# A change to a kernel

A Trainium2 kernel in Tile for eight cores. Each change is traced through the code before it is run; then its result is given, and at the end why.

## The inputs

From the reference program:

~~~python
D_MODEL = 1024
BATCH = 1
SEQ = 512
DEPTH = 1
N_MEM = 256
D_MIX = D_MODEL
D_HGRN = D_MIX // 2
D_POOL = D_MIX - D_HGRN
HGRN_HEADS = 4
HGRN_HEAD_DIM = D_HGRN // HGRN_HEADS
CHUNK = 64
POOL_WINDOWS = (2, 4, 8, 16)
POOL_GROUPS = len(POOL_WINDOWS)
POOL_GROUP_DIM = D_POOL // POOL_GROUPS
D_IN_PROJ = 4 * D_HGRN + D_POOL
D_FF = ((8 * D_MODEL // 3 + 255) // 256) * 256
XA_HEADS = 4
XA_HEAD_DIM = D_MODEL // XA_HEADS
ALPHA = (2.0 * DEPTH) ** 0.25
BETA = (8.0 * DEPTH) ** -0.25
LN_EPS = 1e-5
RMS_EPS = 1e-6
kernel_name = "hymba_hgrn2_pool_macaron_deepnorm"
_drawn_inputs = setup_float32
def setup_float32(seed: int = 0) -> dict:
    key = jax.random.key(0)
    ks = jax.random.split(key, 26)
    L = DEPTH
    nrm = lambda k, shape, scale: jax.random.normal(k, shape, jnp.float32) * scale
    return {
        "x": nrm(ks[0], (BATCH, SEQ, D_MODEL), 1.0),
        "mem": nrm(ks[1], (BATCH, N_MEM, D_MODEL), 1.0),
        "w_ffn1_in": nrm(ks[2], (L, D_MODEL, 2 * D_FF), D_MODEL ** -0.5),
        "w_ffn1_out": nrm(ks[3], (L, D_FF, D_MODEL), BETA * D_FF ** -0.5),
        "ln1_g": 1.0 + nrm(ks[4], (L, D_MODEL), 0.02),
        "ln1_b": nrm(ks[5], (L, D_MODEL), 0.02),
        "w_mix_in": nrm(ks[6], (L, D_MODEL, D_IN_PROJ), D_MODEL ** -0.5),
        "hgrn_lb": nrm(ks[7], (L + 1, D_HGRN), 0.5),
        "hgrn_gnorm": 1.0 + nrm(ks[8], (L, HGRN_HEAD_DIM), 0.02),
        "pool_w": nrm(ks[9], (L, POOL_GROUPS, POOL_GROUP_DIM, POOL_GROUP_DIM), POOL_GROUP_DIM ** -0.5),
        "pool_scale": 1.0 + nrm(ks[10], (L, D_POOL), 0.1),
        "w_mix_out": nrm(ks[11], (L, D_MIX, D_MODEL), BETA * D_MIX ** -0.5),
        "ln2_g": 1.0 + nrm(ks[12], (L, D_MODEL), 0.02),
        "ln2_b": nrm(ks[13], (L, D_MODEL), 0.02),
        "xa_wq": nrm(ks[14], (L, D_MODEL, D_MODEL), D_MODEL ** -0.5),
        "xa_wk": nrm(ks[15], (L, D_MODEL, D_MODEL), D_MODEL ** -0.5),
        "xa_wv": nrm(ks[16], (L, D_MODEL, D_MODEL), BETA * D_MODEL ** -0.5),
        "xa_wo": nrm(ks[17], (L, D_MODEL, D_MODEL), BETA * D_MODEL ** -0.5),
        "ln3_g": 1.0 + nrm(ks[18], (L, D_MODEL), 0.02),
        "ln3_b": nrm(ks[19], (L, D_MODEL), 0.02),
        "w_ffn2_in": nrm(ks[20], (L, D_MODEL, 2 * D_FF), D_MODEL ** -0.5),
        "w_ffn2_out": nrm(ks[21], (L, D_FF, D_MODEL), BETA * D_FF ** -0.5),
        "ln4_g": 1.0 + nrm(ks[22], (L, D_MODEL), 0.02),
        "ln4_b": nrm(ks[23], (L, D_MODEL), 0.02),
    }
def setup_float32(seed=0):
    import zlib
    import numpy as np
    out = dict(_drawn_inputs(seed))
    spreads = {}
    factors = {'ln1_g': 2.789,
     'hgrn_lb': 5.199,
     'hgrn_gnorm': 22.901,
     'ln2_g': 2.862,
     'ln2_b': 2.712,
     'ln3_g': 2.884,
     'ln3_b': 2.806,
     'ln4_g': 7.951,
     'ln4_b': 8.21,
     'pool_scale': 3.48}
    for name, (base, spread) in spreads.items():
        noise = np.random.default_rng([zlib.crc32(name.encode()), seed]).standard_normal(out[name].shape)
        drawn = base * np.exp(spread * noise) if base else spread * noise
        out[name] = __import__('jax').numpy.asarray(drawn.astype(out[name].dtype))
    for name, factor in factors.items():
        out[name] = (out[name] * factor).astype(out[name].dtype)
    return out
def setup_inputs():
    return {k: jnp.asarray(v).astype(jnp.bfloat16) for k, v in setup_float32(0).items()}
~~~

## The kernel

This version passes the check below. Parts that the changes do not touch are left out, as marked.

~~~python
import numpy as np
import ml_dtypes
import concourse.bass as bass
from concourse import mybir
F32 = mybir.dt.float32
BF = mybir.dt.bfloat16
ACT = mybir.ActivationFunctionType
ALU = mybir.AluOpType
AX = mybir.AxisListType
G8 = [list(range(8))]
ALPHA = 2.0 ** 0.25
KT = [(0, 128), (128, 128), (256, 96)]
SMALL = [8, 4, 2, 1]
ROWS = 80
def input_shard_spec():
    c = ("core_a", "core_b", "hbm")
    h = ("core_a", "core_b")
    return {
        "w_ffn1_out": (None, c, None),
        "w_ffn2_out": (None, c, None),
        "hgrn_lb": (None, h),
        "pool_scale": (None, h),
        "pool_w": (None, h, None, None),
        "xa_wk": (None, None, h),
        "xa_wv": (None, None, h),
    }
def _level(n, m):
    s = np.arange(n)[:, None]
    t = np.arange(n)[None, :]
    tb = t % (2 * m)
    base = t - tb
    ref = base + m - 1
    fwd = (tb >= m) & (s > ref) & (s <= t)
    bwd = (tb < m) & (s > t) & (s <= ref)
    return (fwd | bwd).astype(np.float32)
def bc(ap, dim, n):
    shape = list(ap.shape)
    shape[dim] = n
    return ap.broadcast_to(shape)
def _tables():
    i = np.arange(128)
    s, t = i[:, None], i[None, :]
    ident = (s == t).astype(np.float32)
# ... lines 44 to 59 left out
    for r in range(8):
        g, th = r // 2, r % 2
        w = 2 ** (g + 1)
        def band(tile, off):
            tt = np.arange(128)[None, :] + 128 * tile
            ss = np.arange(128)[:, None] + 128 * (tile + off)
            b = ((tt - ss >= 0) & (tt - ss < w) & (ss >= 0)) / np.minimum(tt + 1, w)
            if off == 0:
                b = b - (tt == ss)
            return b.astype(np.float32)
        o = 2 * th
        flag = np.full((128, 128), float(th), np.float32)
        per.append(np.concatenate([band(o, 0), band(o, -1), band(o + 1, 0), band(o + 1, -1), flag], 1))
    per = np.stack(per).astype(ml_dtypes.bfloat16)
    return const, per
def kernel(tc, ins, outs):
    nc = tc.nc
# ... lines 77 to 79 left out
    NCONST = const_np.shape[1]
    ET = mybir.EngineType
# ... lines 82 to 86 left out
    ):
        def bank(shape=(128, 512), dt=F32):
            return ps.tile(list(shape), dt, tag="bank", name="bank")
        def mm(out, l, r, start, stop):
            return nc.tensor.matmul(out, l, r, start=start, stop=stop)
        def hold(later, earlier):
            tc.add_manual_dep(later.ins, earlier.ins.name,
                              mybir.DependencyInfo(mybir.DependencyClass.Sync, mybir.DependencyReason.DATA),
                              reason="keep the queue free for the exchanges")
        wz = sb.tile([128, 512], BF, name="wz")
        nc.vector.memset(wz[:], 0.0)
        pid_v = nc.vector.partition_id()
        pid_p = nc.tensor.partition_id()
        th = pid_p % 2
        scratch = ps1.tile([128, 512], F32, name="scratch")
        def warm(cols):
            while cols > 0:
                n = min(cols, 512)
                mm(scratch[:, 0:n], wz[:, 0:128], wz[:, 0:n], True, True)
                cols -= n
        load = nc.sync.dma_start
        const = sb.tile([128, NCONST], BF, name="const")
        nc.gpsimd.dma_start(out=const[:, 0:128], in_=const_d[:, 0:128])
        xbuf = sb.tile([128, 8, 1024], BF, name="xbuf", tag="xbuf")
        x_sb = [xbuf[:, t, :] for t in range(4)]
        xT = xbuf[:, 4:8, :].rearrange("p a b -> p (a b)").rearrange("p (k t) -> p k t", k=8)
        def load_x(t):
            load(out=x_sb[t], in_=ins["x"][0, 128 * t : 128 * t + 128, :])
        W = {}
        def alloc_w(i):
            W[i] = (sb.tile([128, 8, 352], BF, name=f"wg{i}", tag="wg"), sb.tile([128, 8, 352], BF, name=f"wu{i}", tag="wu"),
                    sb.tile([128, 3, 1024], BF, name=f"wo{i}", tag="wo"))
        alloc_w(1)
        def load_gu(i, k, n):
            wv = ins[f"w_ffn{i}_in"][0].rearrange("(k p) c -> p k c", p=128)
            return [load(out=W[i][q][:, k : k + n, :], in_=wv[:, k : k + n, bass.ds(pid_s * 352 + 2816 * q, 352)])
                    for q in range(2)]
        def load_wo(i):
            wo = ins[f"w_ffn{i}_out"]
            return [load(out=W[i][2][:, 0:2, :], in_=wo[0, 0:256, :].rearrange("(k p) c -> p k c", p=128)),
                    load(out=W[i][2][0:96, 2, :], in_=wo[0, 256:352, :])]
        load_x(0)
        load_x(1)
        pid_s = nc.sync.partition_id()
        load_gu(1, 0, 2)
        load_x(2)
# ... lines 133 to 138 left out
        vec = sb.tile([ROWS, 128], BF, name="vec")
# ... lines 140 to 144 left out
        lbb = sb.tile([128, 2, 128], BF, name="lbb")
        for j in range(2):
            nc.gpsimd.dma_start(out=lbb[:, j, :], in_=bc(ins["hgrn_lb"][j : j + 1, :], 0, 128))
        wmix = sb.tile([128, 8, 8, 128], BF, name="wmix", tag="wmix")
        mv = ins["w_mix_in"][0].rearrange("(k p) c -> p k c", p=128)
        def load_mix(n):
            b = [1, 2, 4, 0, 3][n]
            return load(out=wmix[:, :, n, :], in_=mv[:, :, bass.ds((pid_s // 2) * 128 + b * 512, 128)])
        wk = sb.tile([128, 8, 256], BF, name="wk")
        wv_ = sb.tile([128, 8, 256], BF, name="wv")
        def load_xa(w, n):
            return load(out=w[:], in_=ins[n][0].rearrange("(k p) c -> p k c", p=128))
        mem_sb = sb.tile([128, 1024], BF, name="mem_sb")
        per = sb.tile([128, 640], BF, name="per")
        poolw = sb.tile([128, 128], BF, name="poolw")
        wmo = sb.tile([128, 2, 1024], BF, name="wmo")
        def cst(i, n=1):
            return const[:, i * 128 : (i + n) * 128]
        ident, ones, mean_m, hmean_m, prefix, suffix = (cst(i) for i in range(6))
        masks = const[:, 13 * 128 : 13 * 128 + 160]
        blk = const[:, 13 * 128 + 160 : 13 * 128 + 288]
        eps5 = sb.tile([128, 2], F32, name="eps5")
# ... lines 167 to 169 left out
        def transpose_x(ts):
            for k in (0, 4):
                for t in ts:
                    pt = bank((128, 4, 128), BF)
                    for i in range(4):
                        nc.tensor.transpose(pt[:, i, :], x_sb[t][:, (k + i) * 128 : (k + i + 1) * 128], ident)
                    copy = nc.vector.tensor_copy if t % 2 == 0 else nc.scalar.copy
                    copy(xT[:, k : k + 4, t * 128 : (t + 1) * 128], pt[:])
        cols = sb.tile([128, ROWS], F32, name="cols")
        MB = {(n, c): 4 for n in (1, 2, 4) for c in range(2)}
        zrecv = {}
        for key_, w in MB.items():
            F = 16 if key_[0] == 2 else 32
            zrecv[key_] = [sb.tile([128, 8, w, F], BF, name=f"zr{key_[0]}_{key_[1]}_{j}") for j in range(8 // w)]
        hg1 = sb.tile([128, 2, 8, 256], BF, name="hg1")
        hg3 = [sb.tile([128, 8, 256], BF, name=f"hg3_{j}") for j in range(2)]
        kv = sb.tile([128, 8, 512], BF, name="kv")
        og = [sb.tile([64, 8, 512], BF, name=f"og{j}") for j in range(2)]
        shared = [t[:] for z in zrecv.values() for t in z] + [hg1[:]] + [t[:] for t in hg3] + [kv[:]]
        shared += [t[:] for t in og]
        NS = sum(len(z) for z in zrecv.values()) + 4 + 1 + 2 + 2
        with tc.collective(replica_groups=G8, shared_outs=shared, sems=NS) as cc:
            sem = iter(cc.sems)
            def exchange(dst, src, **kw):
                s = next(sem)
                inc = cc.remote_dma_broadcast_einops(dst, src, remote_sem=s, **kw)
                cc.wait_inc(s, inc, acquire=[dst])
            def scatter(key_, j, cuts):
                w = MB[key_]
                F = 16 if key_[0] == 2 else 32
                snd = sb.tile([128, 8, w, F], BF, name=f"zs{key_[0]}_{key_[1]}_{j}", tag=f"zs{w}_{F}_{j}")
                r = None
                for src, m0 in cuts:
                    m = src.shape[1]
                    dst = snd[:, :, m0 : m0 + m, :]
                    if len(src.shape) == 5:
                        dst = dst.rearrange("p s m (a u) -> p m s a u", a=2)
                    else:
                        dst = dst.rearrange("p s m u -> p m s u")
                    r = nc.scalar.copy(dst, src)
                exchange(zrecv[key_][j][:], snd[:], rearrange="R p S m f -> S p R m f")
                return r
            def newton(y, v, t):
                I32 = mybir.dt.int32
                nc.vector.tensor_scalar(out=t.bitcast(I32), in0=v.bitcast(I32), scalar1=1, scalar2=None,
                                        op0=ALU.logical_shift_right)
                nc.vector.tensor_scalar(out=y.bitcast(I32), in0=t.bitcast(I32), scalar1=-1.0,
                                        scalar2=float(0x5F3759DF), op0=ALU.mult, op1=ALU.add)
                for _ in range(2):
                    nc.vector.tensor_tensor(t, y, y, ALU.mult)
                    nc.vector.scalar_tensor_tensor(out=t, in0=t, scalar=-0.5, in1=v, op0=ALU.mult, op1=ALU.mult)
                    nc.vector.scalar_tensor_tensor(out=y, in0=t, scalar=1.5, in1=y, op0=ALU.add, op1=ALU.mult)
            def reduce_ln(n, c, resid, scale, ah=None, on_act=True):
                pair = n == 2
                zr, w = zrecv[(n, c)], MB[(n, c)]
                zz = sb.tile([128, 8, 2, 32], BF, name=f"zz{n}{c}", tag=f"zz{c}")
                for j in range(8 // w):
                    acc = bank((128, w, 32))
                    ms = slice(w * j, w * j + w)
                    for hf in range(2 if pair else 1):
                        rs = list(range(hf, 8, 2)) if pair else list(range(8))
                        dst = acc[:, :, 16 * hf : 16 * hf + 16] if pair else acc[:]
                        for i, r in enumerate(rs):
                            mm(dst, ident, zr[j][:, r, :, :], i == 0, i == len(rs) - 1)
                    zo, ai, ri = zz[:, ms, 0, :], acc[:], resid[:, ms]
                    if len(resid.shape) == 4:
                        zo, ai = (t.rearrange("p k (a u) -> p k a u", a=2) for t in (zo, ai))
                    nc.vector.scalar_tensor_tensor(out=zo, in0=ai, scalar=scale, in1=ri, op0=ALU.mult, op1=ALU.add)
                    nc.scalar.square(zz[:, ms, 1, :], zz[:, ms, 0, :])
                    if j < 8 // w - 1:
                        yield
                yield
                st = bank((128, 2, 32))
                for k in range(8):
                    mm(st[:].rearrange("p a u -> p (a u)"), mean_m, zz[:, k].rearrange("p a u -> p (a u)"),
                       k == 0, k == 7)
                s4 = sb.tile([128, 4, 32], F32, name=f"s4_{n}{c}", tag=f"s4{c}")
                zc = sb.tile([128, 8, 32], F32, name=f"zc{n}{c}", tag=f"zc{c}")
                hn = hn2[:, :, 32 * c : 32 * c + 32] if pair else sb.tile([128, 8, 32], BF, name=f"hn{n}{c}", tag=f"hn{c}")
                hns[(n, c)] = hn
                g = bc(cols[:, 16 * (n - 1) : 16 * (n - 1) + 8].unsqueeze(2), 2, 32)
                b = bc(cols[:, 16 * (n - 1) + 8 : 16 * n].unsqueeze(2), 2, 32)
                nc.scalar.square(s4[:, 0, :], st[:, 0, :])
                nc.vector.tensor_tensor(s4[:, 1, :], st[:, 1, :], s4[:, 0, :], ALU.subtract)
                y = s4[:, 2, :]
                last = None
                if on_act:
                    nc.vector.tensor_scalar(out=s4[:, 1, :], in0=s4[:, 1, :], scalar1=0.0, scalar2=None, op0=ALU.max)
                    nc.scalar.activation(y, s4[:, 1, :], ACT.Ln, bias=eps5[:, 0:1])
                    last = nc.scalar.activation(y, y, ACT.Exp, scale=-0.5)
                else:
                    nc.vector.tensor_scalar(out=s4[:, 1, :], in0=s4[:, 1, :], scalar1=0.0, scalar2=1e-5,
                                            op0=ALU.max, op1=ALU.add)
                    newton(y, s4[:, 1, :], s4[:, 3, :])
                if pair:
                    yield
                nc.vector.tensor_tensor(zc[:], zz[:, :, 0, :], bc(st[:, 0, :].unsqueeze(1), 1, 8), ALU.subtract)
                nc.vector.tensor_tensor(zc[:], zc[:], g, ALU.mult)
                yield
                np_ = 2 if n == 1 else 1
                for p in range(np_):
                    kw = 8 // np_
                    sl = slice(kw * p, kw * p + kw)
                    nc.vector.tensor_tensor(zc[:, sl, :], zc[:, sl, :], bc(y.unsqueeze(1), 1, kw), ALU.mult)
                    nc.vector.tensor_tensor(hn[:, sl, :], zc[:, sl, :], b[:, sl, :], ALU.add)
                    if n == 1:
                        dst = hg1[:, c, sl, :].rearrange("p k (j r u) -> p (k j) r u", j=2, u=16)
                        src = hn[:, sl, :].rearrange("p k (j u) -> p (k j) u", j=2)
                        exchange(dst, src, repeat="R p q u -> S p q R u")
                yield
                if n == 1:
                    nc.vector.tensor_scalar(out=ah, in0=hn[:], scalar1=ALPHA, scalar2=None, op0=ALU.mult)
            acts, hns = {}, {}
            hn2 = sb.tile([128, 8, 64], BF, name="hn2")
            def gate(n, c, i, m, g, u):
                a, sg = acts[(n, c)]
                r = nc.scalar.activation(sg[0:m, i, :], g, ACT.Silu)
                nc.vector.tensor_tensor(a[0:m, i, :], sg[0:m, i, :], u, ALU.mult)
                return r
            def alloc_act(n, c):
                acts[(n, c)] = (sb.tile([128, 3, 256], BF, name=f"act{n}{c}", tag=f"act{c}"),
                                sb.tile([128, 3, 256], BF, name=f"sg{n}{c}", tag=f"sg{c}"))
            def gate_up_k(n, c, mov):
                wg, wu, _ = W[min(n, 2)]
                alloc_act(n, c)
                pg = [bank((128, 256)) for _ in KT]
                pu = [bank((128, 256)) for _ in KT]
                for k in range(8):
                    for i, (c0, m) in enumerate(KT):
                        mm(pg[i][0:m, :], wg[:, k, c0 : c0 + m], mov(k), k == 0, k == 7)
                        mm(pu[i][0:m, :], wu[:, k, c0 : c0 + m], mov(k), k == 0, k == 7)
                for i, (c0, m) in enumerate(KT):
                    gate(n, c, i, m, pg[i][0:m, :], pu[i][0:m, :])
            def gate_up_i(n, c, i, mov):
                if i == 0:
                    alloc_act(n, c)
                c0, m = KT[i]
                p = bank((128, 2, 256))
                for q, w in enumerate(W[min(n, 2)][0:2]):
                    for k in range(8):
                        r = mov(k)
                        o = p[0:m, q, :]
                        if len(r.shape) == 3:
                            o = o.rearrange("p (r x) -> p r x", r=8)
                        mm(o, w[:, k, c0 : c0 + m], r, k == 0, k == 7)
                return gate(n, c, i, m, p[0:m, 0, :], p[0:m, 1, :])
            def down(n, c, hooks={}):
                wo = W[min(n, 2)][2]
                a = acts[(n, c)][0]
                w = MB[(n, c)]
                r = None
                for j in range(8 // w):
                    cuts = []
                    for mt in range(w * j, w * j + w):
                        if mt % 2 == 0:
                            po = bank((128, 2, 256))
                        for i, (c0, m) in enumerate(KT):
                            mm(po[:, mt % 2, :], wo[0:m, i, mt * 128 : (mt + 1) * 128], a[0:m, i, :], i == 0, i == 2)
                        if mt % 2:
                            o = po[:]
                            o = (o.rearrange("p m (j s u) -> p m s j u", j=2, u=16) if n == 1 else
                                 o.rearrange("p m (s x) -> p m s x", s=8))
                            cuts.append((o, mt - 1 - w * j))
                        if mt in hooks:
                            hooks[mt]()
                    r = scatter((n, c), j, cuts)
                return r
            def out_proj(n, c, w, act):
                for j in range(2):
                    po = bank((128, 4, 128))
                    for q in range(4):
                        mt = 4 * j + q
                        for i in range(2):
                            mm(po[:, q, :], w[:, i, mt * 128 : (mt + 1) * 128], act[i], i == 0, i == 1)
                    o = po[:].rearrange("p m (s u) -> p m s u", u=16)
                    r = scatter((n, c), j, [(o, 0)])
                return r
            def xmov(hf):
                return lambda k: xT[:, k, 256 * hf : 256 * hf + 256]
            load(out=mem_sb[:], in_=ins["mem"][0, bass.ds((pid_s % 2) * 128, 128), :])
            load_xa(wk, "xa_wk")
            load_mix(0)
            load_mix(1)
            EX = sb.tile([128, 4, 8, 128], BF, name="E")
            E, QL = EX[:, 0:2], EX[:, 2:4, 0:7]
            KL = sb.tile([128, 2, 8, 128], BF, name="KL")
            nc.vector.memset(QL[:, :, 0:3, :], 0.0)
            nc.vector.memset(KL[:, :, 0:3, :], 0.0)
            warm(2560)
            transpose_x((0, 1))
            gate_up_k(1, 0, xmov(0))
            transpose_x((2, 3))
            gate_up_i(1, 1, 0, xmov(1))
            hold1 = down(1, 0)
            hold(load_mix(2), hold1)
            load_xa(wv_, "xa_wv")
# ... lines 366 to 369 left out
            memT = sb.tile([128, 8, 128], BF, name="memT")
            pt = bank((128, 8, 128), BF)
            for k in range(8):
                nc.tensor.transpose(pt[:, k, :], mem_sb[:, k * 128 : (k + 1) * 128], ident)
            nc.vector.tensor_copy(memT[:, 0:4, :], pt[:, 0:4, :])
            nc.scalar.copy(memT[:, 4:8, :], pt[:, 4:8, :])
            gate_up_i(1, 1, 1, xmov(1))
            h0 = sb.tile([128, 8, 2, 32], BF, name="h0")
            for hf in range(2):
# ... lines 379 to 383 left out
            pv = bank((128, ROWS), BF)
            nc.tensor.transpose(pv[:, 0:68], vec[0:68, :], ident[0:68, 0:68])
            nc.vector.tensor_copy(cols[:, 0:68], pv[:, 0:68])
            ah1 = sb.tile([128, 8, 2, 2, 16], BF, name="ah1")
            ah2 = sb.tile([128, 8, 64], BF, name="ah2")
            ah3 = [sb.tile([128, 8, 32], BF, name=f"ah3{c}") for c in range(2)]
            lbt = sb.tile([128, 3, 128], F32, name="lbt")
            lb2 = bc(lbt[:, 1, :].unsqueeze(1), 1, 2)
            olb2 = bc(lbt[:, 2, :].unsqueeze(1), 1, 2)
            nc.vector.tensor_tensor(lbt[:, 0, :], lbb[:, 1, :], lbb[:, 0, :], ALU.subtract)
            nc.vector.tensor_scalar(out=lbt[:, 0, :], in0=lbt[:, 0, :], scalar1=40.0, scalar2=None, op0=ALU.min)
            def own(k, t0=0, nt=256):
                return hg1[:, bass.ds(th, 1), k, t0 : t0 + nt].rearrange("p h t -> p (h t)")
            def prev(k, t0=0, nt=256):
                return hg1[:, 0, k, t0 : t0 + nt]
            e = sb.tile([128, 4, 128], F32, name="e")
            l2 = sb.tile([128, 4, 128], F32, name="l2")
            la = sb.tile([128, 4, 128], F32, name="la")
            kk = sb.tile([128, 4, 128], F32, name="kk")
            lf = sb.tile([128, 4, 128], BF, name="lf")
            key = sb.tile([128, 4, 128], BF, name="key")
            iv = sb.tile([128, 4, 256], BF, name="iv")
            def forget_mm(p):
                src = own if p else prev
                pf = bank((128, 2, 128))
                for t in range(2):
                    for k in range(8):
                        mm(pf[:, t, :], src(k, 128 * t, 128), wmix[:, k, 0, :], k == 0, k == 7)
                return pf
            def forget_log(p, pf):
                sl = slice(2 * p, 2 * p + 2)
                first = nc.scalar.activation(e[:, sl, :], pf[:], ACT.Exp, scale=-1.0)
                nc.vector.tensor_scalar(out=e[:, sl, :], in0=e[:, sl, :], scalar1=1e18, scalar2=None, op0=ALU.min)
                nc.scalar.activation(l2[:, sl, :], e[:, sl, :], ACT.Ln, bias=1.0)
                nc.vector.tensor_tensor(la[:, sl, :], e[:, sl, :], lb2, ALU.mult)
                nc.scalar.activation(la[:, sl, :], la[:, sl, :], ACT.Ln, bias=1.0)
                nc.vector.tensor_tensor(kk[:, sl, :], e[:, sl, :], olb2, ALU.mult)
                nc.vector.tensor_tensor(lf[:, sl, :], la[:, sl, :], l2[:, sl, :], ALU.subtract)
                return first
            def forget_key(p):
                sl = slice(2 * p, 2 * p + 2)
                nc.scalar.activation(l2[:, sl, :], l2[:, sl, :], ACT.Exp, scale=-1.0)
                nc.vector.tensor_tensor(key[:, sl, :], kk[:, sl, :], l2[:, sl, :], ALU.mult)
            def values_mm(p):
                src = own if p else prev
                piv = bank((128, 2, 256))
                for t in range(2):
                    for k in range(8):
                        mm(piv[:, t, :], src(k, 128 * t, 128), wmix[:, k, 1:3, :].rearrange("p n c -> p (n c)"),
                           k == 0, k == 7)
                return piv
            S0 = sb.tile([128, 128], BF, name="S0")
            gate_up_i(1, 1, 2, xmov(1))
            ln0 = reduce_ln(1, 0, h0[:, :, 0, :], 0.5, ah1[:, :, 0].rearrange("p k j u -> p k (j u)"), False)
            next(ln0, None)
            next(ln0, None)
            nc.scalar.preload_act_table_set("natural_log_exp_and_others")
            down(1, 1, {1: lambda: next(ln0)})
            nc.scalar.activation(lbt[:, 0, :], lbt[:, 0, :], ACT.Exp)
            nc.scalar.activation(lbt[:, 1, :], lbt[:, 0, :], ACT.Ln, bias=1.0)
            nc.scalar.activation(lbt[:, 1, :], lbt[:, 1, :], ACT.Exp, scale=-1.0)
            next(ln0, None)
            kvs = sb.tile([128, 512], BF, name="kvs")
            pk = bank((128, 2, 128))
# ... lines 448 to 451 left out
            nc.scalar.copy(kvs[:, 0:256], pk[:].rearrange("p c m -> p (c m)"))
            ln1 = reduce_ln(1, 1, h0[:, :, 1, :], 0.5, ah1[:, :, 1].rearrange("p k j u -> p k (j u)"))
            next(ln1)
            next(ln1)
# ... lines 456 to 468 left out
            flag = sb.tile([128, 1], F32, name="flag")
# ... lines 470 to 474 left out
            wq = sb.tile([128, 8, 1024], BF, name="wq", tag="xbuf")
            for k in range(0, 8, 2):
                load(out=wq[:, k : k + 2, :], in_=ins["xa_wq"][0, 128 * k : 128 * k + 256, :].rearrange("(k p) c -> p k c", p=128))
            qg = sb.tile([128, 2, 256], F32, name="qg")
            sqg = sb.tile([128, 2, 256], BF, name="sqg")
            pqg = [bank((128, 256)) for _ in range(2)]
            def qg_mm(n):
                for k in range(8):
                    mm(pqg[n][:], wmix[:, k, 3 + n, :], own(k), k == 0, k == 7)
                nc.scalar.activation(qg[:, n], pqg[n][:], ACT.Exp, scale=-1.0)
            def cap(n):
                nc.vector.tensor_scalar(out=qg[:, n], in0=qg[:, n], scalar1=1e18, scalar2=None, op0=ALU.min)
            def sig(n):
                nc.scalar.activation(qg[:, n], qg[:, n], ACT.Ln, bias=1.0)
                nc.scalar.activation(qg[:, n], qg[:, n], ACT.Exp, scale=-1.0)
            def gated(n):
                nc.vector.tensor_tensor(sqg[:, n], pqg[n][:], qg[:, n], ALU.mult)
            qs = sqg[:, 0, :]
            def exponents(j):
                pa, pb = bank((128, 4, 128)), bank((128, 4, 128))
                mm(pa[:].rearrange("p a b -> p (a b)"), lf[:, 2 + j, :], cst(6, 4), True, True)
                mm(pb[:, 0:3, :].rearrange("p a b -> p (a b)"), lf[:, 2 + j, :], cst(10, 3), True, True)
                mm(pb[:, 3, :], lf[:, 2 + j, :], suffix if j == 0 else prefix, True, True)
                nc.scalar.activation(E[:, j, 0:4, :], pa[:], ACT.Exp)
                nc.scalar.activation(E[:, j, 4:8, :], pb[:], ACT.Exp)
# ... lines 500 to 506 left out
            kkm = sb.tile([128, 2, 128], BF, name="kkm")
# ... lines 508 to 515 left out
            Ep = sb.tile([128, 256], BF, name="Ep")
# ... lines 517 to 532 left out
            ST = [sb.tile([128, 128], BF, name=f"ST{j}") for j in range(3)]
            pz = bank((128, 2, 128))
            pz2 = bank((128, 128))
            q128 = sb.tile([128, 128], BF, name="q128")
            k128 = sb.tile([128, 128], BF, name="k128")
            qp = sb.tile([128, 256], BF, name="qp")
            osq = sb.tile([128, 256], BF, name="osq")
            o1 = sb.tile([128, 256], F32, name="o1")
            rr = sb.tile([128, 256], F32, name="rr")
            om = sb.tile([128, 256], BF, name="om")
# ... lines 543 to 558 left out
            Sm = sb.tile([128, 2, 5, 32], BF, name="Sm")
            Sd = sb.tile([128, 2, 32], BF, name="Sd")
            Sx = sb.tile([128, 2, 128], BF, name="Sx")
            def mask(j):
                nc.vector.tensor_tensor(Sm[:, j], pds[j][:], masks.rearrange("p (l t) -> p l t", t=32), ALU.mult)
            def levels(j):
                with nc.allow_low_precision(reason="one nonzero level per position"):
                    nc.vector.tensor_reduce(Sd[:, j], Sm[:, j].rearrange("p l t -> p t l"), axis=AX.X, op=ALU.add)
            def spread(j):
                nc.vector.tensor_tensor(
                    Sx[:, j].rearrange("p (b t) -> p b t", t=32), bc(Sd[:, j].unsqueeze(1), 1, 4),
                    blk.rearrange("p (b t) -> p b t", t=32), ALU.mult)
            def assemble(j):
                nc.vector.tensor_tensor(ST[j][:], pz[:, j, :], Sx[:, j], ALU.add)
                js = slice(128 * j, 128 * j + 128)
                po[j] = bank((128, 128))
                mm(po[j][:], S0[:], qp[:, js], True, False)
                if j == 1:
                    mm(po[1][:], iv[:, 2, 0:128], ST[2][:], False, False)
                mm(po[j][:], iv[:, 2 + j, 0:128], ST[j][:], False, True)
                nc.scalar.square(osq[:, js], po[j][:])
            def own_values(t):
                piv = bank((128, 256))
                for k in range(8):
                    mm(piv[:], own(k, 128 * t, 128), wmix[:, k, 1:3, :].rearrange("p n c -> p (n c)"), k == 0, k == 7)
                nc.scalar.copy(iv[:, 2 + t, :], piv[:])
# ... lines 585 to 590 left out
            esf = sb.tile([128, 2, 128], BF, name="esf")
# ... lines 592 to 598 left out
            ksf = sb.tile([128, 2, 128], BF, name="ksf")
# ... lines 600 to 617 left out
            pl = sb.tile([128, 256], BF, name="pl")
            pm = sb.tile([128, 256], BF, name="pm")
            nc.scalar.copy(pl[:], ppl[:].rearrange("p a b -> p (a b)"))
            def norm(j):
                js = slice(128 * j, 128 * j + 128)
                pms = bank((128, 128))
                mm(pms[:], hmean_m, osq[:, js], True, True)
                nc.scalar.activation(rr[:, js], pms[:], ACT.Ln, bias=eps5[:, 1:2])
                nc.scalar.activation(rr[:, js], rr[:, js], ACT.Exp, scale=-0.5)
            def out_rows(j):
                js = slice(128 * j, 128 * j + 128)
                nc.vector.tensor_tensor(o1[:, js], po[j][:], gs[:, js], ALU.mult)
                nc.vector.tensor_tensor(om[:, js], o1[:, js], rr[:, js], ALU.mult)
            assemble(0)
# ... lines 632 to 636 left out
            mm(ppm[:], poolw[:], pl[:], True, True)
            nc.scalar.activation(pm[:], ppm[:], ACT.Copy, scale=cols[:, 67:68])
            norm(0)
            warm(400)
            assemble(1)
            gs = sb.tile([128, 256], BF, name="gs")
            nc.vector.tensor_scalar(out=gs[:], in0=sqg[:, 1, :], scalar1=cols[:, 66:67], scalar2=None, op0=ALU.mult)
            out_rows(0)
            warm(400)
            norm(1)
            out_rows(1)
            warm(500)
            for j in range(2):
                js = slice(128 * j, 128 * j + 128)
                hold2 = out_proj(2, j, wmo, [om[:, js], pm[:, js]])
            wxo = sb.tile([128, 8, 1024], BF, name="wxo", tag="wmix")
# ... lines 653 to 659 left out
            load_wo(2)
            g = [reduce_ln(2, c, ah1[:, :, :, c, :], 1.0) for c in range(2)]
            for c in (0, 0, 0, 1, 1, 0, 0):
                next(g[c])
            warm(1600)
            next(g[1])
            next(g[1])
            next(g[1])
            warm(300)
            qT = sb.tile([128, 8, 64], BF, name="qT")
            pq = [bank((128, 4, 64)) for _ in range(2)]
            for c in range(2):
                cs = slice(32 * c, 32 * c + 32)
                if c == 1:
                    warm(600)
                for m in range(8):
                    for k in range(8):
                        mm(pq[m // 4][:, m % 4, cs], wq[:, k, m * 128 : (m + 1) * 128], hn2[:, k, cs], k == 0, k == 7)
            nc.vector.tensor_scalar(out=ah2[:], in0=hn2[:], scalar1=ALPHA, scalar2=None, op0=ALU.mult)
            nc.scalar.activation(qT[:, 0:4], pq[0][:], ACT.Copy, scale=1.0 / 16)
            nc.vector.tensor_scalar(out=qT[:, 4:8], in0=pq[1][:], scalar1=1.0 / 16, scalar2=None, op0=ALU.mult)
            warm(700)
            pss = [bank((128, 256)) for _ in range(2)]
            pe = sb.tile([128, 2, 256], F32, name="pe")
            pb_ = sb.tile([128, 2, 256], BF, name="pb_")
            mx = sb.tile([128, 2, 2], F32, name="mx")
            ppt = [bank((128, 2, 128), BF) for _ in range(2)]
            pT = sb.tile([128, 2, 2, 128], BF, name="pT")
# ... lines 688 to 699 left out
            for a in range(2):
                warm(1200 if a == 0 else 300)
                for t in range(2):
                    nc.tensor.transpose(ppt[a][:, t, :], pb_[:, a, 128 * t : 128 * t + 128], ident)
                nc.vector.tensor_copy(pT[:, a], ppt[a][:])
            oa = sb.tile([128, 8, 64], BF, name="oa")
            for a in range(2):
                pao = bank((128, 4, 64))
                warm(200)
                for b in range(2):
                    h = 2 * a + b
# ... lines 711 to 714 left out
                nc.scalar.copy(oa[:, 4 * a : 4 * a + 4], pao[:])
            warm(400)
            zz = sb.tile([128, 8, 2, 64], BF, name="zz3")
            for j in range(2):
                acc = bank((128, 4, 64))
                ms = slice(4 * j, 4 * j + 4)
                for m in range(4):
                    for k in range(8):
                        mm(acc[:, m, :], wxo[:, k, (4 * j + m) * 128 : (4 * j + m + 1) * 128], oa[:, k, :], k == 0, k == 7)
                nc.vector.tensor_tensor(zz[:, ms, 0, :], acc[:], ah2[:, ms], ALU.add)
                nc.scalar.square(zz[:, ms, 1, :], zz[:, ms, 0, :])
            warm(900)
            st = bank((128, 2, 64))
            for k in range(8):
                mm(st[:].rearrange("p a u -> p (a u)"), mean_m, zz[:, k].rearrange("p a u -> p (a u)"), k == 0, k == 7)
            s4 = sb.tile([128, 3, 64], F32, name="s43")
            nc.scalar.square(s4[:, 0, :], st[:, 0, :])
            nc.vector.tensor_tensor(s4[:, 1, :], st[:, 1, :], s4[:, 0, :], ALU.subtract)
            nc.vector.tensor_scalar(out=s4[:, 1, :], in0=s4[:, 1, :], scalar1=0.0, scalar2=None, op0=ALU.max)
            nc.scalar.activation(s4[:, 2, :], s4[:, 1, :], ACT.Ln, bias=eps5[:, 0:1])
            nc.scalar.activation(s4[:, 2, :], s4[:, 2, :], ACT.Exp, scale=-0.5)
            nc.scalar.preload_act_table_set("silu_and_others")
            hn3 = [sb.tile([128, 8, 32], BF, name=f"hn3{c}") for c in range(2)]
            for c in range(2):
                cs = slice(32 * c, 32 * c + 32)
                zc = sb.tile([128, 8, 32], F32, name=f"zc3{c}", tag=f"zc{c}")
                nc.vector.tensor_tensor(zc[:], zz[:, :, 0, cs], bc(st[:, 0, cs].unsqueeze(1), 1, 8), ALU.subtract)
                nc.vector.tensor_tensor(zc[:], zc[:], bc(cols[:, 32:40].unsqueeze(2), 2, 32), ALU.mult)
                nc.vector.tensor_tensor(zc[:], zc[:], bc(s4[:, 2, cs].unsqueeze(1), 1, 8), ALU.mult)
                nc.vector.tensor_tensor(hn3[c][:], zc[:], bc(cols[:, 40:48].unsqueeze(2), 2, 32), ALU.add)
                exchange(hg3[c][:], hn3[c][:].rearrange("p k x -> p (k x)"), repeat="R p f -> S p R f")
            for c in range(2):
                nc.vector.tensor_scalar(out=ah3[c][:], in0=hn3[c][:], scalar1=ALPHA, scalar2=None, op0=ALU.mult)
            def run(g):
                for _ in g:
                    pass
            def mov2(j):
                v = hg3[j][:].rearrange("p r (k x) -> p r k x", k=8)
                return lambda k: v[:, :, k, :]
            def store(j, hn):
                pot = bank((64, 512), BF)
                for k in range(8):
                    nc.tensor.transpose(pot[32 * (k // 4) : 32 * (k // 4) + 32, (k % 4) * 128 : (k % 4) * 128 + 128],
                                        hn[:, k, :], ident)
                orow = sb.tile([64, 512], BF, name=f"orow{j}")
                nc.vector.tensor_copy(orow[:], pot[:])
                exchange(og[j][:], orow[:], repeat="R p f -> S p R f")
                for q in range(2):
                    for h in range(2):
                        eng = nc.sync if h == 0 or j == 0 else nc.scalar
                        r0 = 256 * h + 128 * j
                        eng.dma_start(
                            out=outs[0][0, r0 : r0 + 128, 512 * q : 512 * q + 512].rearrange("(r u) c -> u r c", u=16),
                            in_=og[j][32 * q + 16 * h : 32 * q + 16 * h + 16])
            warm(7000)
            for i in range(3):
                gate_up_i(4, 0, i, mov2(0))
            gate_up_i(4, 1, 0, mov2(1))
            down(4, 0)
            gate_up_i(4, 1, 1, mov2(1))
            ln = reduce_ln(4, 0, ah3[0], 0.5, None, False)
            next(ln)
            next(ln)
            gate_up_i(4, 1, 2, mov2(1))
            next(ln)
            next(ln)
            nc.scalar.preload_act_table_set("natural_log_exp_and_others")
            down(4, 1)
            store(0, hns[(4, 0)])
            warm(1000)
            run(reduce_ln(4, 1, ah3[1], 0.5))
            warm(3500)
            store(1, hns[(4, 1)])
~~~

## The check

Each version is built for the chip and then run in the instruction-level simulator with its race detector on. The run must end, and the outputs must be finite and agree with the reference within bounds. A version can fail by a data race, a semaphore race, a deadlock, NaN or inf, wrong values, a read of memory that it has not written, or a refusal by the build. The simulator fills memory that was never written with NaN and refuses most reads of bytes that still belong to an earlier tile. Tile gives a tile its slot at its first write; tiles of one tag take their slots in the order in which the code first writes them, while other ready work may be reordered; a deadlock over slots is found when the kernel is built. The race detector takes semaphore waits and drains, with what follows from them, as order. Queue order serves between TensorE's matmuls and transposes, except in the row-tile case below; on another engine it does not order a compute instruction's write after an earlier compute instruction's read, whatever the distance. It also counts as data races, when nothing orders them, two engines on one PSUM bank and 32-partition quadrant, reads included; two matmuls from different row tiles of one tiling mode into one bank and quadrant; and two Pool instructions in which different Q7 cores both read or both write the same 16 partitions, the cores being counted from each operand's start partition. A wait on an engine's compute instruction covers its earlier compute instructions. Most reads of SBUF or PSUM bytes last written under another tensor's name are refused, padding included.

## Change 1, to the kernel above

~~~diff
--- before.py
+++ after.py
@@ -176,18 +176,19 @@
                     copy = nc.vector.tensor_copy if t % 2 == 0 else nc.scalar.copy
                     copy(xT[:, k : k + 4, t * 128 : (t + 1) * 128], pt[:])
         cols = sb.tile([128, ROWS], F32, name="cols")
-        MB = {(n, c): 4 for n in (1, 2, 4) for c in range(2)}
+        FW = {(1, 0): 32, (1, 1): 32, (2, 0): 16, (2, 1): 16, (4, 0): 32, (4, 1): 16, (4, 2): 16}
+        MB = {key_: 4 for key_ in FW}
         zrecv = {}
         for key_, w in MB.items():
-            F = 16 if key_[0] == 2 else 32
+            F = FW[key_]
             zrecv[key_] = [sb.tile([128, 8, w, F], BF, name=f"zr{key_[0]}_{key_[1]}_{j}") for j in range(8 // w)]
         hg1 = sb.tile([128, 2, 8, 256], BF, name="hg1")
         hg3 = [sb.tile([128, 8, 256], BF, name=f"hg3_{j}") for j in range(2)]
         kv = sb.tile([128, 8, 512], BF, name="kv")
-        og = [sb.tile([64, 8, 512], BF, name=f"og{j}") for j in range(2)]
+        og = [sb.tile([4 * FW[(4, j)], 8, 256], BF, name=f"og{j}") for j in range(3)]
         shared = [t[:] for z in zrecv.values() for t in z] + [hg1[:]] + [t[:] for t in hg3] + [kv[:]]
         shared += [t[:] for t in og]
-        NS = sum(len(z) for z in zrecv.values()) + 4 + 1 + 2 + 2
+        NS = sum(len(z) for z in zrecv.values()) + 4 + 1 + 2 + 3
         with tc.collective(replica_groups=G8, shared_outs=shared, sems=NS) as cc:
             sem = iter(cc.sems)
             def exchange(dst, src, **kw):
@@ -196,7 +197,7 @@
                 cc.wait_inc(s, inc, acquire=[dst])
             def scatter(key_, j, cuts):
                 w = MB[key_]
-                F = 16 if key_[0] == 2 else 32
+                F = FW[key_]
                 snd = sb.tile([128, 8, w, F], BF, name=f"zs{key_[0]}_{key_[1]}_{j}", tag=f"zs{w}_{F}_{j}")
                 r = None
                 for src, m0 in cuts:
@@ -221,10 +222,11 @@
                     nc.vector.scalar_tensor_tensor(out=y, in0=t, scalar=1.5, in1=y, op0=ALU.add, op1=ALU.mult)
             def reduce_ln(n, c, resid, scale, ah=None, on_act=True):
                 pair = n == 2
+                F = 32 if pair else FW[(n, c)]
                 zr, w = zrecv[(n, c)], MB[(n, c)]
-                zz = sb.tile([128, 8, 2, 32], BF, name=f"zz{n}{c}", tag=f"zz{c}")
+                zz = sb.tile([128, 8, 2, F], BF, name=f"zz{n}{c}", tag=f"zz{c}")
                 for j in range(8 // w):
-                    acc = bank((128, w, 32))
+                    acc = bank((128, w, F))
                     ms = slice(w * j, w * j + w)
                     for hf in range(2 if pair else 1):
                         rs = list(range(hf, 8, 2)) if pair else list(range(8))
@@ -239,16 +241,16 @@
                     if j < 8 // w - 1:
                         yield
                 yield
-                st = bank((128, 2, 32))
+                st = bank((128, 2, F))
                 for k in range(8):
                     mm(st[:].rearrange("p a u -> p (a u)"), mean_m, zz[:, k].rearrange("p a u -> p (a u)"),
                        k == 0, k == 7)
-                s4 = sb.tile([128, 4, 32], F32, name=f"s4_{n}{c}", tag=f"s4{c}")
-                zc = sb.tile([128, 8, 32], F32, name=f"zc{n}{c}", tag=f"zc{c}")
-                hn = hn2[:, :, 32 * c : 32 * c + 32] if pair else sb.tile([128, 8, 32], BF, name=f"hn{n}{c}", tag=f"hn{c}")
+                s4 = sb.tile([128, 4, F], F32, name=f"s4_{n}{c}", tag=f"s4{c}")
+                zc = sb.tile([128, 8, F], F32, name=f"zc{n}{c}", tag=f"zc{c}")
+                hn = hn2[:, :, 32 * c : 32 * c + 32] if pair else sb.tile([128, 8, F], BF, name=f"hn{n}{c}", tag=f"hn{c}")
                 hns[(n, c)] = hn
-                g = bc(cols[:, 16 * (n - 1) : 16 * (n - 1) + 8].unsqueeze(2), 2, 32)
-                b = bc(cols[:, 16 * (n - 1) + 8 : 16 * n].unsqueeze(2), 2, 32)
+                g = bc(cols[:, 16 * (n - 1) : 16 * (n - 1) + 8].unsqueeze(2), 2, F)
+                b = bc(cols[:, 16 * (n - 1) + 8 : 16 * n].unsqueeze(2), 2, F)
                 nc.scalar.square(s4[:, 0, :], st[:, 0, :])
                 nc.vector.tensor_tensor(s4[:, 1, :], st[:, 1, :], s4[:, 0, :], ALU.subtract)
                 y = s4[:, 2, :]
@@ -271,6 +273,11 @@
                     kw = 8 // np_
                     sl = slice(kw * p, kw * p + kw)
                     nc.vector.tensor_tensor(zc[:, sl, :], zc[:, sl, :], bc(y.unsqueeze(1), 1, kw), ALU.mult)
+                    if n == 4:
+                        nc.vector.tensor_tensor(hn[:].rearrange("p (q a) x -> p a q x", q=2),
+                                                zc[:].rearrange("p (a q) x -> p a q x", q=2),
+                                                b.rearrange("p (a q) x -> p a q x", q=2), ALU.add)
+                        continue
                     nc.vector.tensor_tensor(hn[:, sl, :], zc[:, sl, :], b[:, sl, :], ALU.add)
                     if n == 1:
                         dst = hg1[:, c, sl, :].rearrange("p k (j r u) -> p (k j) r u", j=2, u=16)
@@ -287,8 +294,9 @@
                 nc.vector.tensor_tensor(a[0:m, i, :], sg[0:m, i, :], u, ALU.mult)
                 return r
             def alloc_act(n, c):
-                acts[(n, c)] = (sb.tile([128, 3, 256], BF, name=f"act{n}{c}", tag=f"act{c}"),
-                                sb.tile([128, 3, 256], BF, name=f"sg{n}{c}", tag=f"sg{c}"))
+                N = 8 * FW[(n, c)]
+                acts[(n, c)] = (sb.tile([128, 3, N], BF, name=f"act{n}{c}", tag=f"act{c}"),
+                                sb.tile([128, 3, N], BF, name=f"sg{n}{c}", tag=f"sg{c}"))
             def gate_up_k(n, c, mov):
                 wg, wu, _ = W[min(n, 2)]
                 alloc_act(n, c)
@@ -304,7 +312,7 @@
                 if i == 0:
                     alloc_act(n, c)
                 c0, m = KT[i]
-                p = bank((128, 2, 256))
+                p = bank((128, 2, 8 * FW[(n, c)]))
                 for q, w in enumerate(W[min(n, 2)][0:2]):
                     for k in range(8):
                         r = mov(k)
@@ -318,16 +326,17 @@
                 a = acts[(n, c)][0]
                 w = MB[(n, c)]
                 r = None
+                F = FW[(n, c)]
                 for j in range(8 // w):
                     cuts = []
                     for mt in range(w * j, w * j + w):
                         if mt % 2 == 0:
-                            po = bank((128, 2, 256))
+                            po = bank((128, 2, 8 * F))
                         for i, (c0, m) in enumerate(KT):
                             mm(po[:, mt % 2, :], wo[0:m, i, mt * 128 : (mt + 1) * 128], a[0:m, i, :], i == 0, i == 2)
                         if mt % 2:
                             o = po[:]
-                            o = (o.rearrange("p m (j s u) -> p m s j u", j=2, u=16) if n == 1 else
+                            o = (o.rearrange("p m (j s u) -> p m s j u", j=2, u=16) if n == 1 and F == 32 else
                                  o.rearrange("p m (s x) -> p m s x", s=8))
                             cuts.append((o, mt - 1 - w * j))
                         if mt in hooks:
@@ -749,39 +758,56 @@
                 for _ in g:
                     pass
             def mov2(j):
-                v = hg3[j][:].rearrange("p r (k x) -> p r k x", k=8)
-                return lambda k: v[:, :, k, :]
+                v = hg3[min(j, 1)][:].rearrange("p r (k x) -> p r k x", k=8)
+                xs = slice(0, 32) if j == 0 else slice(16 * j - 16, 16 * j)
+                return lambda k: v[:, :, k, xs]
             def store(j, hn):
-                pot = bank((64, 512), BF)
-                for k in range(8):
-                    nc.tensor.transpose(pot[32 * (k // 4) : 32 * (k // 4) + 32, (k % 4) * 128 : (k % 4) * 128 + 128],
-                                        hn[:, k, :], ident)
-                orow = sb.tile([64, 512], BF, name=f"orow{j}")
+                F = FW[(4, j)]
+                pot = bank((4 * F, 256), BF)
+                for q in range(2):
+                    nc.tensor.transpose(pot[:, 128 * q : 128 * q + 128],
+                                        hn[:, 4 * q : 4 * q + 4, :].rearrange("p a x -> p (a x)"), ident)
+                orow = sb.tile([4 * F, 256], BF, name=f"orow{j}")
                 nc.vector.tensor_copy(orow[:], pot[:])
                 exchange(og[j][:], orow[:], repeat="R p f -> S p R f")
-                for q in range(2):
-                    for h in range(2):
-                        eng = nc.sync if h == 0 or j == 0 else nc.scalar
-                        r0 = 256 * h + 128 * j
+            def write(j):
+                F = FW[(4, j)]
+                for a in range(4):
+                    for h in range(F // 16):
+                        p0 = F * a + 16 * h
+                        r0 = 256 * h if j == 0 else 256 * j - 128
+                        eng = nc.scalar if j == 2 and a % 2 else nc.sync
                         eng.dma_start(
-                            out=outs[0][0, r0 : r0 + 128, 512 * q : 512 * q + 512].rearrange("(r u) c -> u r c", u=16),
-                            in_=og[j][32 * q + 16 * h : 32 * q + 16 * h + 16])
+                            out=outs[0][0, r0 : r0 + 128, 256 * a : 256 * a + 256].rearrange("(r u) c -> u r c", u=16),
+                            in_=og[j][p0 : p0 + 16])
             warm(7000)
             for i in range(3):
                 gate_up_i(4, 0, i, mov2(0))
-            gate_up_i(4, 1, 0, mov2(1))
+            for i in range(2):
+                gate_up_i(4, 1, i, mov2(1))
             down(4, 0)
-            gate_up_i(4, 1, 1, mov2(1))
-            ln = reduce_ln(4, 0, ah3[0], 0.5, None, False)
-            next(ln)
-            next(ln)
             gate_up_i(4, 1, 2, mov2(1))
-            next(ln)
-            next(ln)
+            gate_up_i(4, 2, 0, mov2(2))
+            down(4, 1)
+            ln0 = reduce_ln(4, 0, ah3[0], 0.5)
+            ln1 = reduce_ln(4, 1, ah3[1][:, :, 0:16], 0.5)
+            ln2 = reduce_ln(4, 2, ah3[1][:, :, 16:32], 0.5)
+            next(ln0)
+            next(ln0)
+            gate_up_i(4, 2, 1, mov2(2))
+            gate_up_i(4, 2, 2, mov2(2))
             nc.scalar.preload_act_table_set("natural_log_exp_and_others")
-            down(4, 1)
+            down(4, 2, {3: lambda: next(ln0)})
+            run(ln0)
+            next(ln1)
+            next(ln1)
             store(0, hns[(4, 0)])
-            warm(1000)
-            run(reduce_ln(4, 1, ah3[1], 0.5))
-            warm(3500)
+            next(ln1)
+            run(ln1)
             store(1, hns[(4, 1)])
+            write(0)
+            run(ln2)
+            warm(2000)
+            store(2, hns[(4, 2)])
+            write(1)
+            write(2)
~~~

### Trace

1. The hunks, in order.
   - `FW` replaces the hard-coded F, `MB` gains key (4,2), and `zrecv` shapes follow.
   - `og` becomes three tiles, [128,8,256], [64,8,256], [64,8,256]; `NS` ends in 3.
   - `scatter` takes F from `FW`; this touches tags `zs4_16_*`.
   - `reduce_ln` uses F for `zz`, `acc`, `st`, `s4`, `zc`, `hn`, `g`, `b`; c=2 brings tags `zz2`, `s42`, `zc2`, `hn2`.
   - For n=4 a permuted `hn` write with `continue`.
   - `alloc_act`, `gate_up_i`, `down` take widths of 8F; tags `act2`, `sg2`.
   - `mov2` slices `hg3[1]` into halves; `store` does two wide transposes; `write` holds the output DMAs.
   - The final schedule runs three chunks.

2. Semaphores. `zrecv` holds 7 keys × 2 = 14 tiles, so `NS` = 14+4+1+2+3 = 24. Uses: seven `scatter` keys × 2 = 14; the n=1 branch of `reduce_ln` 2×2 = 4; `kv` 1; `hg3` 2; `store` 3. That is 24, so `next(sem)` never runs out, and each semaphore serves one exchange. The `kv` exchange lies in left-out lines, but its count is that of the unchanged term.

3. Space per partition. `og` goes from 2×8192 to 3×4096 bytes, down 4096. `zrecv` (4,1) falls from 4096 to 2048 and (4,2) adds 2048: level. New: `act2` and `sg2` 768 each, `zz2` 512, `s42` 256, `zc2` 512. `orow` goes from 2048 to 1536. The net is a decrease of about 1.7 KiB, even before any padding on the small tiles; `hn42` adds at most a small tile.

4. Does the new tag collide? `tag=f"hn{c}"` at c=2 is `hn2`, and `hn2 = sb.tile([128, 8, 64], BF, name="hn2")` exists; its default tag may be the same. If so, `hn42` waits for the old tile's release. The old tile's readers are the `wq` matmuls and the `ah2` multiply, long before chunk (4,2). None depends on `hn42`, so no slot cycle. The slot is sized to the larger tile, and `hn42` is written whole before `store(2)` reads it. Tag `s42` does not equal `s43`, and `zc2`, `zz2` meet no other printed tag.

5. Shared send buffers. `zs4_16_j` now serves (2,0), (2,1), (4,1), (4,2) in that order. The first write of each snd follows the release of the one before, hence the send that reads it. Peers need nothing from a later chunk to take an earlier send. `zs4_32_j` serves (1,0), (1,1), (4,0).

6. Pair case. For n=2 `FW` is 16, but `F = 32 if pair`. So `acc` is [128,4,32], filled by halves 16 wide, and `zr` is 16 wide as `scatter` sends it. `hn2[:, :, 32 * c : ...]` stays 32 wide. For n=1 F=32 leaves everything as it was.

7. Narrow chunk (4,1). `mov2(1)` gives v[:, :, k, 0:16], shape [128,8,16]; `o.rearrange("p (r x) -> p r x", r=8)` on 128 columns gives x=16. `mov2(2)` gives 16:32, `mov2(0)` 0:32 of `hg3[0]`. The two groups q of a bank are finished one after the other, so the second `start` clears bits of a completed group only. In `down`, `po` is (128,2,128) and column s·16+x goes to core s through "p m (s x) -> p m s x". Residuals are `ah3[1][:, :, 0:16]` and 16:32, the same tokens. `acc` is [128,4,16] and matches `zr[j][:, r, :, :]`.

8. Permuted write. With `np_`=1, kw=8, hn[4q+a] = zc[2a+q]·… + b[2a+q]. At a=0,q=0: tile 0 to 0; a=1,q=1: tile 3 to 5; a=3,q=1: tile 7 to 7. Is the operand legal? Each has three free dimensions; `b` steps 2, 1, 0. The Trainium skill's VectorE state page names the two-tensor layout as three 3-D patterns, and the unchanged n=2 `scalar_tensor_tensor` already takes `ri` with steps that do not merge, [8,2,16]. Partitions stay in dim 0. `continue` skips the plain write; the yield after the loop remains, and all eight tiles are written.

9. Store. hn[:, 4q:4q+4, :] merged is [128,4F]; its transpose is [4F,128] in `pot[:, 128q:...]`. Row F·a+x, column 128q+p holds feature 128(2a+q)+p = 256a+128q+p. `write` sends row F·a+16h+u to columns 256a..256a+255. Rows: the old formula 256h+128j gave x=16h+u. New: j=0 gives 0 and 256; j=1 gives 128; j=2 gives 384. All 512 rows × 1024 columns are covered once. The transposes have unit step and even length, so the PSUM page's pairwise writing of 2-byte outputs lands in place; `pot` for F=32 is 512 bytes on 128 partitions, one bank.

10. Could `write(0)` after `store(1)` read `og[0]` too early? `exchange` ends with `cc.wait_inc(s, inc, acquire=[dst])`, naming `og[j][:]`, and the DMA reads that tile later in the code, so the dependency holds wherever the DMA is queued. The DMAs on `nc.scalar` for j=2 read disjoint partitions and write disjoint columns.

11. Generator trips and waits. ln0: two `next` calls give both `acc` groups; the hook at mt=3 of `down(4, 2)` runs `st`, Ln, Exp and the first `zc` ops; `run(ln0)` finishes. At the hook two `po` banks plus `st` are live. How many banks the tag has is in left-out lines, but `gate_up_k` holds six at once. Can the ACT queue block here? The hook's Ln waits for (4,0) data, sent by every core in `down(4, 0)` before any of this, so no cycle between cores. ln1: two, one, then `run`; ln2 wholly by `run`. Each `store` comes after its `hn` is complete. The rebinding of `ln0` leaves the earlier lambda already spent.

12. Activation tables and arithmetic. Silu gates for (4,2) precede the preload of `natural_log_exp_and_others`; afterwards come squares, copies, Ln and Exp. `on_act=True` for all three clamps variance at 0 and adds `eps5`. `s4` row 3 is unwritten and unread. `act` rows past m are not read, since `a[0:m, i, :]` is used.

13. Weighing. No fault stands. The riskiest new access is the permuted `hn` with the merged transpose, closed by 4q+a = position of tile 2a+q and the 256a column base in `write`; the shared tag `hn2` comes next, closed by its readers' early end. The forecast is a pass, with residual doubt over builder checks on new shapes.

Verdict before the run: it passes the check (chance of passing: 85 in 100).

### Result

The version passed the check.

## Why change 1 passed

A near version was refused by the build:

~~~text
AssertionError: matmul: the stationary operand (lhsT) lowers to [[256, 128], [64, 4], [1, 32]], which must be a [K, M] pattern with exactly one free dimension (got 3 dims including the partition dim); slice or rearrange lhsT so its free dims merge (the compiler back end: "RHS AP can only have one free dimension")
~~~

From that version to this one:

~~~diff
--- before.py
+++ after.py
@@ -274,4 +274,9 @@
                     sl = slice(kw * p, kw * p + kw)
                     nc.vector.tensor_tensor(zc[:, sl, :], zc[:, sl, :], bc(y.unsqueeze(1), 1, kw), ALU.mult)
+                    if n == 4:
+                        nc.vector.tensor_tensor(hn[:].rearrange("p (q a) x -> p a q x", q=2),
+                                                zc[:].rearrange("p (a q) x -> p a q x", q=2),
+                                                b.rearrange("p (a q) x -> p a q x", q=2), ALU.add)
+                        continue
                     nc.vector.tensor_tensor(hn[:, sl, :], zc[:, sl, :], b[:, sl, :], ALU.add)
                     if n == 1:
@@ -762,5 +767,5 @@
                 for q in range(2):
                     nc.tensor.transpose(pot[:, 128 * q : 128 * q + 128],
-                                        hn[:].rearrange("p (a q) x -> p q a x", q=2)[:, q], ident)
+                                        hn[:, 4 * q : 4 * q + 4, :].rearrange("p a x -> p (a x)"), ident)
                 orow = sb.tile([4 * F, 256], BF, name=f"orow{j}")
                 nc.vector.tensor_copy(orow[:], pot[:])
~~~

The riskiest place is the new transpose in `store`, which turns four tiles of `hn` at once. The rule comes from the near version's message: the stationary operand must be a [K, M] pattern with exactly one free dimension.

The near version sliced `hn[:].rearrange("p (a q) x -> p q a x", q=2)[:, q]`. In chunk (4,0) `hn` is [128,8,32], so every second tile steps 2·32 = 64 elements over runs of 32. That is the message's `[[256, 128], [64, 4], [1, 32]]`, two free dimensions that cannot merge, and the build refused it.

This version moves the permutation into the VectorE write. `hn[:].rearrange("p (q a) x -> p a q x", q=2)` puts feature tile 2a+q at position 4q+a. Then `hn[:, 4 * q : 4 * q + 4, :]` has steps 32 and 1, and merges into one dimension of 128 elements (64 when F is 16).

The order survives: row F·a+x, column 128q+p of `pot` is feature 256a+128q+p, and `write` sends row group a to columns 256a to 256a+255. The strided pattern of `mov2` is allowed because there it is the moving operand. The pass shows the builder and simulator accept this; a chip was not run.

The trace in hindsight. The forecast was right. Steps 8 and 9 decided it: the position 4q+a and the merged slice are traced correctly, and step 13 names that pair as the riskiest access. The trace never states that the stationary operand may have only one free dimension; it merely calls the slice "merged".

Step 8 is false in "`ri` with steps that do not merge, [8,2,16]". `ri` is `resid[:, ms]` with four tiles, so [4,2,16]; its steps in `ah1` are 64, 32 and 1, and 64 = 2·32, so the first two merge. It is no precedent for three free dimensions. The result settles that the builder accepts the new add.

The doubts over tag `hn2` and the bank count close as well.

To carry over. When a transpose is widened to take several tiles at once, work out the steps of the operand that becomes stationary: its free dimensions must merge into one, so any permutation has to be done in the write that fills the tile or elsewhere.
